# A change to a kernel

A Trainium2 kernel in Tile. Each change is traced through the code before it is run; then its result is given, and at the end why.

## The inputs

From the reference program:

~~~python
D_MODEL = 1024
BATCH = 1
SEQ = 2048
DEPTH = 1
DEC_BATCH = 8
DEC_SEQ = 4
PAST_LEN = 16384
PAGE_SIZE = 128
CHUNK = 128
A_WIDTH = D_MODEL // 2
A_GROUPS = 4
A_GDIM = A_WIDTH // A_GROUPS
POOL_WINDOWS = (2, 4, 8, 16)
B_GROUPS = len(POOL_WINDOWS)
B_WIDTH = D_MODEL // 4
B_GDIM = B_WIDTH // B_GROUPS
POOL_STATE = max(POOL_WINDOWS) - 1
MEM_LEN = 256
C_HEADS = 4
C_WIDTH = D_MODEL // 4
C_HEAD_DIM = C_WIDTH // C_HEADS
N_BRANCH = 3
D_IN = 2 * A_WIDTH + B_WIDTH + C_WIDTH + N_BRANCH * D_MODEL
D_FF = ((8 * D_MODEL // 3) + 127) // 128 * 128
CONV_W = 3
EPS = 1e-6
kernel_name = "hybrid_gmlp_pool_memxattn_decoder_step"
_drawn_inputs = setup_inputs
def setup_inputs(seed: int = 0) -> dict:
    key = jax.random.key(seed)
    ks = jax.random.split(key, 29)
    f32 = jnp.float32
    def nrm(k, shape, scale=1.0):
        return jax.random.normal(k, shape, f32) * scale
    def gain(k, shape):
        return 1.0 + 0.05 * jax.random.normal(k, shape, f32)
    L = DEPTH
    return {
        'x_prompt': nrm(ks[0], (BATCH, SEQ, D_MODEL)),
        'x_sample': nrm(ks[1], (DEC_BATCH, DEC_SEQ, D_MODEL)),
        'mem_prompt': nrm(ks[2], (BATCH, MEM_LEN, D_MODEL)),
        'cache_mem_k': nrm(ks[3], (L, DEC_BATCH, MEM_LEN, C_HEADS, C_HEAD_DIM)),
        'cache_mem_v': nrm(ks[4], (L, DEC_BATCH, MEM_LEN, C_HEADS, C_HEAD_DIM)),
        'state_pool': nrm(ks[5], (L, DEC_BATCH, POOL_STATE, B_WIDTH)),
        'state_conv': nrm(ks[6], (L, DEC_BATCH, CONV_W - 1, D_FF)),
        'norm_mix_pre': gain(ks[7], (L, D_MODEL)),
        'norm_mix_post': gain(ks[8], (L, D_MODEL)),
        'norm_ffn_pre': gain(ks[9], (L, D_MODEL)),
        'norm_ffn_post': gain(ks[10], (L, D_MODEL)),
        'w_in': nrm(ks[11], (L, D_MODEL, D_IN), D_MODEL ** -0.5),
        'b_gate': nrm(ks[12], (L, N_BRANCH * D_MODEL), 0.01),
        'gmlp_ln_g': gain(ks[13], (L, A_WIDTH)),
        'gmlp_ln_b': nrm(ks[14], (L, A_WIDTH), 0.01),
        'w_spatial': nrm(ks[15], (L, A_GROUPS, CHUNK, CHUNK), CHUNK ** -0.5),
        'b_spatial': gain(ks[16], (L, A_GROUPS, CHUNK)),
        'w_pool': nrm(ks[17], (L, B_GROUPS, B_GDIM, B_GDIM), B_GDIM ** -0.5),
        'pool_scale': gain(ks[18], (L, B_WIDTH)),
        'mem_norm': gain(ks[19], (L, D_MODEL)),
        'w_mem_kv': nrm(ks[20], (L, D_MODEL, 2 * C_WIDTH), D_MODEL ** -0.5),
        'w_branch_a': nrm(ks[21], (L, A_WIDTH, D_MODEL), A_WIDTH ** -0.5),
        'w_branch_b': nrm(ks[22], (L, B_WIDTH, D_MODEL), B_WIDTH ** -0.5),
        'w_branch_c': nrm(ks[23], (L, C_WIDTH, D_MODEL), C_WIDTH ** -0.5),
        'w_out': nrm(ks[24], (L, D_MODEL, D_MODEL), D_MODEL ** -0.5),
        'w_up': nrm(ks[25], (L, D_MODEL, 2 * D_FF), D_MODEL ** -0.5),
        'conv_w': nrm(ks[26], (L, CONV_W, D_FF), CONV_W ** -0.5),
        'conv_b': nrm(ks[27], (L, D_FF), 0.01),
        'w_down': nrm(ks[28], (L, D_FF, D_MODEL), D_FF ** -0.5),
    }
def setup_inputs(seed=0):
    import zlib
    import numpy as np
    out = dict(_drawn_inputs(seed))
    spreads = {}
    factors = {'b_gate': 8.0, 'gmlp_ln_b': 6.026, 'conv_b': 8.0}
    for name, (base, spread) in spreads.items():
        noise = np.random.default_rng([zlib.crc32(name.encode()), seed]).standard_normal(out[name].shape)
        drawn = base * np.exp(spread * noise) if base else spread * noise
        out[name] = __import__('jax').numpy.asarray(drawn.astype(out[name].dtype))
    for name, factor in factors.items():
        out[name] = (out[name] * factor).astype(out[name].dtype)
    return out
~~~

## The kernel

This version passes the check below. Parts that the changes do not touch are left out, as marked.

~~~python
from contextlib import ExitStack
from functools import partial
import concourse.bass as bass
import concourse.tile as tile
from concourse import mybir
from concourse.masks import make_identity
from concourse._compat import with_exitstack
F32 = mybir.dt.float32
F32R = mybir.dt.float32r
AF = mybir.ActivationFunctionType
ALU = mybir.AluOpType
AX = mybir.AxisListType
P = 128
D = 1024
SEQ = 2048
NB = 4
TB = 512
NTT = 4
NS = 32
SB = 1
AW = 512
BW = 256
M = 256
DFF = 2816
NF = DFF // P
EPS = 1e-6
PSTATE = 15
NTB = TB + NS
NFM = 2 * P + NS
FSB = 1024
GRP = 2
def subs_of(n):
    k = -(-n // 512)
    step = n // k
    return [(i * step, step) for i in range(k)]
@with_exitstack
def decoder_step(ctx: ExitStack, tc: tile.TileContext, A: dict, O: dict):
    nc = tc.nc
    V, S, G, T, DMA = nc.vector, nc.scalar, nc.gpsimd, nc.tensor, nc.sync
    PS = bass.MemoryType.PSUM
    ctx.enter_context(nc.allow_non_contiguous_dma(reason="weight column blocks"))
    perm = ctx.enter_context(tc.tile_pool(name="perm", bufs=1))
    big = ctx.enter_context(tc.tile_pool(name="big", bufs=6))
    rawp = ctx.enter_context(tc.tile_pool(name="rawp", bufs=2))
    ring = ctx.enter_context(tc.tile_pool(name="ring", bufs=3))
    stat = ctx.enter_context(tc.tile_pool(name="stat", bufs=4))
    w4 = ctx.enter_context(tc.tile_pool(name="w4", bufs=4))
    psm = ctx.enter_context(tc.tile_pool(name="psm", bufs=5, space=PS))
    pst = ctx.enter_context(tc.tile_pool(name="pst", bufs=3, space=PS))
    hdp = ctx.enter_context(tc.tile_pool(name="hdp", bufs=1, space=bass.MemoryType.DRAM))
    def mm():
        return psm.tile([P, 512], F32, name="mm", tag="mm")
    def tp():
        return pst.tile([P, 512], F32, name="tp", tag="tp")
    hd = [hdp.tile([P, D], F32, name=f"hd{i}") for i in range(SEQ // P)]
    hds = hdp.tile([NS, D], F32, name="hds")
    x2 = A["x_prompt"].rearrange("b t d -> (b t) d")
    xs2 = A["x_sample"].rearrange("b t d -> (b t) d")
    w_in = A["w_in"][0].rearrange("(k p) c -> p k c", p=P)
# ... lines 60 to 65 left out
    ident = perm.tile([P, P], F32, name="ident")
    make_identity(nc, ident)
    mhalf = perm.tile([P, 1], F32, name="mhalf")
    G.memset(mhalf, -0.5)
    def load_raw(*parts):
        r = rawp.tile([P, 2048], F32, name="raw", tag="raw")
        o = 0
        views = []
        for ap in parts:
            n = ap.shape[1] * ap.shape[2]
            v = r[:, o:o + n].rearrange("p (a b) -> p a b", a=ap.shape[1])
            DMA.dma_start(v, ap)
            views.append(v)
            o += n
        return r, views
    def split_unit(src):
        a, b = src.shape[1], src.shape[2]
        u = ring.tile([P, 2, 1024], F32R, name="u", tag="u")
        uv = u.rearrange("p s (a b) -> p s a b", a=a)
        S.copy(uv[:, 0], src)
        V.tensor_tensor(uv[:, 1], src, uv[:, 0].bitcast(F32), ALU.subtract)
        return uv
    def pair_units(ap):
        _, (v,) = load_raw(ap)
        return lambda i: split_unit(v[:, :, i * P:(i + 1) * P])
    def xk(halves, k, hl, c0, n):
        per = halves[0].shape[2]
        return halves[k // per][:, hl, k % per, c0:c0 + n]
    def mtile(ps, u, xT, c0, n, ks=range(8)):
        ks = list(ks)
        for i, k in enumerate(ks):
            T.matmul(ps, lhsT=u[:, 0, k], rhs=xk(xT, k, 0, c0, n), start=i == 0, stop=False)
            T.matmul(ps, lhsT=u[:, 0, k], rhs=xk(xT, k, 1, c0, n), start=False, stop=False)
            T.matmul(ps, lhsT=u[:, 1, k], rhs=xk(xT, k, 0, c0, n), start=False, stop=i == len(ks) - 1)
    def tok_mm(ps, lh, ll, wh, wl, first, last):
        T.matmul(ps, lhsT=lh, rhs=wh, start=first, stop=False)
        T.matmul(ps, lhsT=lh, rhs=wl, start=False, stop=False)
        T.matmul(ps, lhsT=ll, rhs=wh, start=False, stop=last)
    def rstd_of(ss, n, scale):
        r = stat.tile([P, 1], F32, name="rs", tag="rs")
        G.tensor_scalar(r[:n], ss, scale, EPS, ALU.mult, ALU.add)
        r2 = stat.tile([P, 1], F32, name="rs2", tag="rs2")
        G.tensor_tensor(r2[:n], r[:n], mhalf[:n], ALU.pow)
        return r2[:n]
    def row_bcast(pool, src, name, tag=None):
        t = pool.tile([P, src.shape[-1]], F32, name=name, tag=tag or name)
        DMA.dma_start(t, src.partition_broadcast(P) if len(src.shape) == 1 else src.broadcast_to([P, src.shape[-1]]))
        return t
    def row_rstd(y, n):
        ss2 = stat.tile([P, 2], F32, name="ss2", tag="ss2")
        for ch in range(2):
            jk = tp()
            S.activation(jk[:n], y[:, ch * 512:(ch + 1) * 512], AF.Square, accum_out=ss2[:n, ch:ch + 1])
        return rstd2(ss2, n)
    def rstd2(ss2, n):
        ss = stat.tile([P, 1], F32, name="ss", tag="ss")
        G.tensor_tensor(ss[:n], ss2[:n, 0:1], ss2[:n, 1:2], ALU.add)
        return rstd_of(ss[:n], n, 1.0 / D)
    def norm_transpose(src, n, grow, dst, c0, loaded=False):
        if loaded:
            xt = src
        else:
            xt = w4.tile([P, D], F32, name="xt", tag="w4")
            DMA.dma_start(xt[:n], src)
        r = row_rstd(xt[:n], n)
        V.scalar_tensor_tensor(xt[:n], xt[:n], r, grow[:n], ALU.mult, ALU.mult)
        per = dst[0].shape[2]
        for q in range(2):
            t = tp()
            for i in range(4):
                k = 4 * q + i
                T.transpose(t[:, i * n:(i + 1) * n], xt[:n, k * P:(k + 1) * P], ident[:n, :n])
            for h in range(4 // per):
                d = dst[(4 * q) // per + h]
                tv = t[:, h * per * n:(h + 1) * per * n].rearrange("p (k c) -> p k c", c=n)
                S.copy(d[:, 0, :, c0:c0 + n], tv)
                V.tensor_tensor(d[:, 1, :, c0:c0 + n], tv, d[:, 0, :, c0:c0 + n].bitcast(F32), ALU.subtract)
    def w3(ps, wh, wl, xh, xl, first, last):
        T.matmul(ps, lhsT=wh, rhs=xh, start=first, stop=False)
        T.matmul(ps, lhsT=wh, rhs=xl, start=False, stop=False)
        T.matmul(ps, lhsT=wl, rhs=xh, start=False, stop=last)
    def back_rows(fm, c0, n):
        rows = w4.tile([P, D], F32, name="rows", tag="w4")
        for q in range(2):
            t = tp()
            for i in range(4):
                T.transpose(t[:n, i * P:(i + 1) * P], fm[:, 4 * q + i, c0:c0 + n], ident)
            S.copy(rows[:n, q * 512:(q + 1) * 512], t[:n])
        return rows
    def finish(y, n, grow, rsrc, dst, eng, rr=None):
        if rr is None:
            rr = w4.tile([P, D], F32, name="rr", tag="w4")
        DMA.dma_start(rr[:n], rsrc)
        r = row_rstd(y, n)
        V.scalar_tensor_tensor(y, y, r, grow[:n], ALU.mult, ALU.mult)
        eng.tensor_tensor(y, y, rr[:n], ALU.add)
        DMA.dma_start(dst, y)
    vecs = perm.tile([P, 114], F32, name="vecs")
    vb = perm.tile([P, 24], F32, name="vb")
    carry = perm.tile([P, 2, NF], F32, name="carry")
    G.memset(carry, 0.0)
    scT = perm.tile([P, 16, NF], F32, name="scT")
    def stage_h(s):
        fpre = row_bcast(w4, A["norm_ffn_pre"], "fpre", tag="w4")
        hT = [big.tile([P, 2, 2, FSB + NS], F32R, name="hT", tag="half") for _ in range(4)]
        for ti in range(FSB // P):
            norm_transpose(hd[s * (FSB // P) + ti], P, fpre, hT, ti * P)
        if s == 1:
            norm_transpose(hds, NS, fpre, hT, FSB)
        return hT
    with ExitStack() as mctx:
        mc = mctx.enter_context(tc.tile_pool(name="mc", bufs=1, reuse_waits="tile"))
        w2 = mctx.enter_context(tc.tile_pool(name="w2", bufs=10, reuse_waits="tile"))
        ep = mctx.enter_context(tc.tile_pool(name="ep", bufs=1, reuse_waits="tile"))
        kT = mc.tile([P, 2, 2, M], F32R, name="kT")
        Vm = mc.tile([P, 2, M], F32, name="Vm")
        def new_half():
            return big.tile([P, 2, 4, NTB], F32R, name="half", tag="half")
        def stage_x(b):
            xT = [new_half(), new_half()]
            for tt in range(NTT):
                r0 = b * TB + tt * P
                norm_transpose(x_first if r0 == 0 else x2[r0:r0 + P], P, pre_row, xT, tt * P, r0 == 0)
            if b == SB:
                norm_transpose(xs2, NS, pre_row, xT, TB)
            return xT
        C = {}
        def stage_consts():
            vl = w4.tile([P, D], F32, name="vl", tag="w4")
            DMA.dma_start(vl[0:24, 0:P], A["b_gate"][0].rearrange("(r p) -> r p", p=P))
            DMA.dma_start(vl[24:90, 0:P], A["conv_w"][0].rearrange("k (f p) -> (k f) p", p=P))
            DMA.dma_start(vl[90:112, 0:P], A["conv_b"][0].rearrange("(r p) -> r p", p=P))
            DMA.dma_start(vl[112:114, 0:P], A["pool_scale"][0].rearrange("(r p) -> r p", p=P))
            t = tp()
            T.transpose(t[:, 0:114], vl[:114, 0:P], ident[:114, :114])
            V.tensor_copy(vecs, t[:, 0:114])
            V.tensor_scalar(vb, t[:, 0:24], 0.5, None, ALU.mult)
            st = A["state_conv"].rearrange("l b j (f p) -> (l b j f) p", p=P)
            sl_ = w4.tile([P, D], F32, name="stc", tag="w4")
            t = tp()
            for i, (r0, rn) in enumerate(((0, 128), (128, 128), (256, 96))):
                DMA.dma_start(sl_[:rn, i * P:(i + 1) * P], st[r0:r0 + rn])
                T.transpose(t[:, r0:r0 + rn], sl_[:rn, i * P:(i + 1) * P], ident[:rn, :rn])
            V.tensor_copy(scT.rearrange("p r f -> p (r f)"), t[:, 0:352])
            lng = row_bcast(mc, A["gmlp_ln_g"], "lng")
            lnb = row_bcast(mc, A["gmlp_ln_b"], "lnb")
            bsp = mc.tile([P, 4, P], F32, name="bsp")
            DMA.dma_start(bsp, A["b_spatial"].rearrange("o g t -> o (g t)").broadcast_to([P, 4 * P]).rearrange("p (g t) -> p g t", g=4))
            wsT = mc.tile([P, 4, P], F32, name="wsT")
            wsn = w4.tile([P, D], F32, name="wsn", tag="w4")
            wv = wsn[:, 0:512].rearrange("p (g s) -> p g s", g=4)
            DMA.dma_start(wv, A["w_spatial"][0].rearrange("g t s -> t g s"))
            G.affine_select(out=wv, in_=wv, compare_op=ALU.is_ge, fill=0.0, base=0,
                            pattern=[[0, 4], [-1, P]], channel_multiplier=1)
            t = tp()
            for g in range(4):
                T.transpose(t[:, g * P:(g + 1) * P], wv[:, g], ident)
            V.tensor_copy(wsT.rearrange("p g t -> p (g t)"), t)
            wbd = mc.tile([NS, 4, NS], F32, name="wbd")
            wbn = w4.tile([P, D], F32, name="wbn", tag="w4")
            wbv = wbn[:NS, 0:4 * NS].rearrange("p (g s) -> p g s", g=4)
            G.memset(wbv, 0.0)
            for b in range(8):
                DMA.dma_start(wbv[4 * b:4 * b + 4, :, 4 * b:4 * b + 4],
                              A["w_spatial"][0][:, 0:4, 0:4].rearrange("g t s -> t g s"))
            G.affine_select(out=wbv, in_=wbv, compare_op=ALU.is_ge, fill=0.0, base=0,
                            pattern=[[0, 4], [-1, NS]], channel_multiplier=1)
            t = tp()
            for g in range(4):
                T.transpose(t[:NS, g * NS:(g + 1) * NS], wbv[:, g], ident[:NS, :NS])
            V.tensor_copy(wbd.rearrange("p g t -> p (g t)"), t[:NS, 0:4 * NS])
            wpb = mc.tile([P, 2, P], F32, name="wpb")
            G.memset(wpb, 0.0)
            for g in range(4):
                r = (g % 2) * 64
                DMA.dma_start(wpb[r:r + 64, g // 2, r:r + 64], A["w_pool"][0, g])
            icnt = mc.tile([P, 2, PSTATE], F32, name="icnt")
            DMA.dma_start(icnt, A["icnt"])
            hal = mc.tile([P, 2, PSTATE], F32, name="hal")
            G.memset(hal, 0.0)
            post_row = row_bcast(mc, A["norm_mix_post"], "post_row")
            C.update(lng=lng, lnb=lnb, bsp=bsp, wsT=wsT, wbd=wbd, wpb=wpb, icnt=icnt, hal=hal, post_row=post_row)
        def stage_mem():
            mrow = row_bcast(w4, A["mem_norm"], "mrow", tag="w4")
            memT = big.tile([P, 8, M], F32, name="memT", tag="half")
            for mt in range(2):
                xn = w4.tile([P, D], F32, name="xt", tag="w4")
# ... lines 253 to 273 left out
            km = w4.tile([P, D], F32, name="km", tag="w4")
# ... lines 275 to 287 left out
        def win3(ap, nb):
            return ap.rearrange("p (b l) -> p b l", b=nb)
        def pool_mean(E, i, nb, L, out, first):
            def w2v():
                s = w2.tile([P, NTB], F32, name="s", tag="w2")
                return win3(s[:, 0:nb * L], nb)
            Tn = L - PSTATE
            s = w2v()
            if i == 0:
                V.tensor_tensor(s[:, :, 13:L], E[:, :, 13:L], E[:, :, 12:L - 1], ALU.add)
                s2 = w2v()
                V.tensor_tensor(s2[64:, :, 15:L], s[64:, :, 15:L], s[64:, :, 13:L - 2], ALU.add)
                lo, hi, wl, wh = s, s2, 2, 4
            else:
                V.tensor_tensor(s[:, :, 1:L], E[:, :, 1:L], E[:, :, 0:L - 1], ALU.add)
                s4 = w2v()
                V.tensor_tensor(s4[:, :, 3:L], s[:, :, 3:L], s[:, :, 1:L - 2], ALU.add)
                s8 = s
                V.tensor_tensor(s8[:, :, 7:L], s4[:, :, 7:L], s4[:, :, 3:L - 4], ALU.add)
                V.tensor_tensor(s4[64:, :, 15:L], s8[64:, :, 15:L], s8[64:, :, 7:L - 8], ALU.add)
                lo, hi, wl, wh = s8, s4, 8, 16
            for (a, z, sw, w) in ((0, 64, lo, wl), (64, P, hi, wh)):
                V.scalar_tensor_tensor(out[a:z], sw[a:z, :, 15:L], 1.0 / w, E[a:z, :, 15:L],
                                       ALU.mult, ALU.subtract)
                if first:
                    V.tensor_tensor(out[a:z, 0, 0:15], sw[a:z, 0, 15:30], C["icnt"][a:z, i], ALU.mult)
                    V.tensor_tensor(out[a:z, 0, 0:15], out[a:z, 0, 0:15], E[a:z, 0, 15:30], ALU.subtract)
        def mixer(b, xT):
            smp = b == SB
            n_all = NTB if smp else TB
            subs = subs_of(n_all)
            tts = [(tt * P, P) for tt in range(NTT)] + ([(TB, NS)] if smp else [])
            psv = [mm() for _ in tts]
            for kh in range(2):
                _, (wr,) = load_raw(w_in[:, 4 * kh:4 * kh + 4, AW:2 * AW])
                for kq in range(2):
                    u = split_unit(wr[:, 2 * kq:2 * kq + 2])
                    for ti, (c0, n) in enumerate(tts):
                        for k in range(2):
                            kk = 4 * kh + 2 * kq + k
                            tok_mm(psv[ti][:n], xk(xT, kk, 0, c0, n), xk(xT, kk, 1, c0, n),
                                   u[:, 0, k], u[:, 1, k], kk == 0, kk == 7)
            if b == 0:
                stage_consts()
            vns = []
            for ti, (c0, n) in enumerate(tts):
                vg = w2.tile([P, NTB], F32, name="vg", tag="w2")
                vv = vg[:n, 0:AW]
                S.activation(vv, psv[ti][:n], AF.Gelu_apprx_tanh)
                bs = stat.tile([P, 6], F32, name="bs", tag="bs")
                V.bn_stats(bs[:n], vv)
                ba = stat.tile([P, 2], F32, name="ba", tag="ba")
                V.bn_aggr(ba[:n], bs[:n])
                r = rstd_of(ba[:n, 1:2], n, 1.0)
                V.scalar_tensor_tensor(vv, vv, ba[:n, 0:1], C["lng"][:n], ALU.subtract, ALU.mult)
                V.scalar_tensor_tensor(vv, vv, r, C["lnb"][:n], ALU.mult, ALU.add)
                vns.append(vg)
                if c0 == TB:
                    DMA.dma_start(O["new_gmlp_v"].rearrange("l b t c -> (l b t) c"), vv)
            brA, brB = new_half(), new_half()
            pu = pair_units(w_in[:, :, 2 * AW:2 * AW + BW])
            pooled = []
            if smp:
                spn = w4.tile([P, D], F32, name="spn", tag="w4")
                DMA.dma_start(spn[:120, 0:BW], A["state_pool"].rearrange("l b s c -> (l b s) c"))
                DMA.dma_start(O["new_pool_sample"][0][:, 0:11], A["state_pool"][0][:, 4:15])
                nps = w4.tile([P, D], F32, name="nps", tag="w4")
            if b == NB - 1:
                npp = w4.tile([P, D], F32, name="npp", tag="w4")
            for i in range(2):
                u = pu(i)
                E = w2.tile([P, NTB], F32, name="E", tag="w2")[:, 0:PSTATE + TB]
                V.tensor_copy(E[:, 0:PSTATE], C["hal"][:, i])
                if smp:
                    Es = ep.tile([P, 8 * 19], F32, name="Es")
# ... lines 363 to 366 left out
                for (c0, n) in subs:
                    ps = mm()
                    mtile(ps[:, :n], u, xT, c0, n)
                    e = min(c0 + n, TB)
                    S.copy(E[:, PSTATE + c0:PSTATE + e], ps[:, 0:e - c0])
                    if smp and e < c0 + n:
                        V.tensor_copy(Es3[:, :, 15:19], win3(ps[:, e - c0:n], 8))
                V.tensor_copy(C["hal"][:, i], E[:, TB:TB + PSTATE])
                po = w2.tile([P, NTB], F32, name="po", tag="w2")
                pool_mean(win3(E, 1), i, 1, PSTATE + TB, win3(po[:, 0:TB], 1), b == 0)
                if smp:
                    pool_mean(Es3, i, 8, 19, win3(po[:, TB:NTB], 8), False)
                    t = tp()
                    sc = w2.tile([P, NTB], F32, name="sc", tag="w2")
# ... lines 381 to 400 left out
            qq = big.tile([P, 2, 2, NTB], F32R, name="qq", tag="half")
            qT = []
            if smp:
                sw = big.tile([P, 4352], F32, name="sw", tag="half")
# ... lines 405 to 424 left out
            for ti in range(NTT):
# ... lines 426 to 433 left out
                nm = stat.tile([P, 2, 2], F32, name="nm", tag="nm")
                sm = stat.tile([P, 4], F32, name="sm", tag="sm")
                pr = w4.tile([P, 4, M], F32, name="pr", tag="w4")
# ... lines 437 to 445 left out
                pT = w4.tile([P, 4, 2, P], F32, name="pT", tag="w4")
# ... lines 447 to 465 left out
            for gp in range(2):
                pu = pair_units(w_in[:, :, gp * 256:gp * 256 + 256])
                for gi in range(2):
                    g = 2 * gp + gi
                    u = pu(gi)
                    ug = w2.tile([P, NTB], F32, name="ug", tag="w2")
# ... lines 472 to 479 left out
                    av = w2.tile([P, NTB], F32, name="av", tag="w2")
# ... lines 481 to 496 left out
            for jp in range(4):
                c = slice(jp * 256, jp * 256 + 256)
                gates = {}
                for i in range(3):
                    pu = pair_units(w_in[:, :, 1536 + i * D + jp * 256:1536 + i * D + jp * 256 + 256])
                    for jj in range(2):
                        j = 2 * jp + jj
                        u = pu(jj)
                        gt = w2.tile([P, NTB], F32, name="gt", tag="w2")
                        for (c0, n) in subs:
                            ps = mm()
                            mtile(ps[:, :n], u, xT, c0, n)
                            S.activation(gt[:, c0:c0 + n], ps[:, :n], AF.Tanh,
                                         bias=vb[:, i * 8 + j:i * 8 + j + 1], scale=0.5)
                        gates[i, jj] = gt
                r, _ = load_raw(w_a[:, :, c], w_b[:, :, c], w_c[:, :, c])
                rv = r.rearrange("p (k c) -> p k c", k=8)
                for jj in range(2):
# ... lines 515 to 517 left out
                    for (c0, n) in subs:
                        for gt, ks in ((g0, range(4)), (g1, range(4, 6)), (g2, range(6, 8))):
                            ps = mm()
                            mtile(ps[:, :n], u, [brA, brB], c0, n, ks)
                            V.scalar_tensor_tensor(gt[:, c0:c0 + n], gt[:, c0:c0 + n], 1.0, ps[:, :n],
                                                   ALU.add, ALU.mult)
                    V.tensor_tensor(g0[:, 0:n_all], g0[:, 0:n_all], g1[:, 0:n_all], ALU.add)
                    V.tensor_tensor(g0[:, 0:n_all], g0[:, 0:n_all], g2[:, 0:n_all], ALU.add)
                    hi = mg[j // 4][:, 0, j % 4, 0:n_all]
                    S.activation(hi, g0[:, 0:n_all], AF.Copy, scale=0.5)
                    V.scalar_tensor_tensor(mg[j // 4][:, 1, j % 4, 0:n_all], g0[:, 0:n_all], 0.5,
                                           hi.bitcast(F32), ALU.mult, ALU.subtract)
            return mg
        def outproj(b, mg):
            smp = b == SB
            nt = NTT - 2 if smp else NTT
            if b < NB - 1:
                mix = big.tile([P, 4352], F32, name="mix", tag="half")
                mixv = [[mix[:, ti * D + ch * 512:ti * D + (ch + 1) * 512] for ti in range(nt)] for ch in range(2)]
            else:
                mixv = [[w2.tile([P, NTB], F32, name="mixh", tag="w2")[:, 0:512] for _ in range(nt)] for _ in range(2)]
            if smp:
                mixF = mix[:, 2 * D:2 * D + 8 * NFM].rearrange("p (m c) -> p m c", m=8)
            ss2 = [stat.tile([P, 2], F32, name="ss2", tag="ss2") for _ in range(nt)]
            for ch in range(2):
                pso = [mm() for _ in range(nt)]
                if smp:
                    psf = [mm(), mm(), mm(), tp()]
                for kh in range(2):
                    _, (wr,) = load_raw(w_out[:, 4 * kh:4 * kh + 4, ch * 512:(ch + 1) * 512])
                    for kq in range(2):
                        u = split_unit(wr[:, 2 * kq:2 * kq + 2])
                        for k in range(2):
                            kk = 4 * kh + 2 * kq + k
                            for ti in range(nt):
                                tok_mm(pso[ti], xk(mg, kk, 0, ti * P, P), xk(mg, kk, 1, ti * P, P),
                                       u[:, 0, k], u[:, 1, k], kk == 0, kk == 7)
                            if smp:
                                for m in range(4):
                                    w3(psf[m][:, 0:NFM], u[:, 0, k, m * P:(m + 1) * P], u[:, 1, k, m * P:(m + 1) * P],
                                       xk(mg, kk, 0, 2 * P, NFM), xk(mg, kk, 1, 2 * P, NFM), kk == 0, kk == 7)
                for ti in range(nt):
                    S.activation(mixv[ch][ti], pso[ti], AF.Square, accum_out=ss2[ti][:, ch:ch + 1])
                    S.copy(mixv[ch][ti], pso[ti])
                if smp:
                    for m in range(4):
                        (V.tensor_copy if m % 2 else S.copy)(mixF[:, 4 * ch + m], psf[m][:, 0:NFM])
            for ti in range(nt):
                xr = w4.tile([P, D], F32, name="xr", tag="w4")
                DMA.dma_start(xr, x2[b * TB + ti * P:b * TB + (ti + 1) * P])
                r = rstd2(ss2[ti], P)
                for ch in range(2):
                    m_, cs = mixv[ch][ti], slice(ch * 512, (ch + 1) * 512)
                    V.scalar_tensor_tensor(m_, m_, r, C["post_row"][:, cs], ALU.mult, ALU.mult)
                    V.tensor_tensor(m_, m_, xr[:, cs], ALU.add)
                    DMA.dma_start(hd[b * NTT + ti][:, cs], m_)
            if smp:
                for g, n in ((0, P), (1, P), (2, NS)):
                    r0 = b * TB + (2 + g) * P
                    mS = back_rows(mixF, g * P, n)
                    finish(mS[:n], n, C["post_row"], x2[r0:r0 + P] if n == P else xs2,
                           hd[b * NTT + 2 + g] if n == P else hds, V)
        def sample_attn(sw, brB):
            ck = A["cache_mem_k"][0].rearrange("b (a p) h d -> b p a (h d)", p=P)
# ... lines 582 to 597 left out
            nm = stat.tile([P, 1], F32, name="nm1", tag="nm1")
            sm = stat.tile([P, 1], F32, name="sm1", tag="sm1")
            V.tensor_reduce(nm, sc[:, 0:M], AX.X, ALU.max, negate=True)
            S.activation(pr, sc[:, 0:M], AF.Exp, bias=nm, accum_out=sm)
            V.reciprocal(sm, sm)
            V.tensor_scalar(pr, pr, sm, None, ALU.mult)
            t = tp()
            for mt in range(2):
# ... lines 606 to 617 left out
            for hp in range(2):
                for hh in range(2):
                    sl = slice(64 * hh, 64 * hh + 64)
                    hi = win3(brB[sl, 0, 2 + hp, TB:NTB], 8)
                    lo = win3(brB[sl, 1, 2 + hp, TB:NTB], 8)
                    S.copy(hi, aov[sl, :, hp, hh])
                    V.tensor_tensor(lo, aov[sl, :, hp, hh], hi.bitcast(F32), ALU.subtract)
        x_first = w4.tile([P, D], F32, name="xt", tag="w4")
        DMA.dma_start(x_first, x2[0:P])
        pre_row = row_bcast(mc, A["norm_mix_pre"], "pre_row")
        xT_next = stage_x(0)
        for b in range(NB):
            xT = xT_next
            mg = mixer(b, xT)
            if b + 1 < NB:
                xT_next = stage_x(b + 1)
            else:
                hT0 = stage_h(0)
            outproj(b, mg)
    with ExitStack() as fctx:
        fc = fctx.enter_context(tc.tile_pool(name="fc", bufs=1, reuse_waits="tile"))
        ap_ = fctx.enter_context(tc.tile_pool(name="ap", bufs=6, reuse_waits="tile"))
        cp = fctx.enter_context(tc.tile_pool(name="cp", bufs=1, reuse_waits="tile"))
        fpost = row_bcast(fc, A["norm_ffn_post"], "fpost")
        def cw(k, f):
            return vecs[:, 24 + k * NF + f:25 + k * NF + f]
        def conv_out():
            cf = scT.rearrange("p r f -> p (r f)")
            o2 = O["new_conv_sample"].rearrange("l b j (f p) -> (l b j f) p", p=P)
            t = tp()
            ob = w4.tile([P, D], F32, name="ob", tag="w4")
            for i, (r0, rn) in enumerate(((0, 128), (128, 128), (256, 96))):
                T.transpose(t[:rn, i * P:(i + 1) * P], cf[:, r0:r0 + rn], ident)
                V.tensor_copy(ob[:rn, i * P:(i + 1) * P], t[:rn, i * P:(i + 1) * P])
                DMA.dma_start(o2[r0:r0 + rn], ob[:rn, i * P:(i + 1) * P])
            T.transpose(t[:2 * NF, 3 * P:4 * P], carry.rearrange("p j f -> p (j f)"), ident)
            V.tensor_copy(ob[:2 * NF, 3 * P:4 * P], t[:2 * NF, 3 * P:4 * P])
            DMA.dma_start(O["new_conv_prompt"].rearrange("l b j (f p) -> (l b j f) p", p=P),
                          ob[:2 * NF, 3 * P:4 * P])
        def ffn(s, hT, pending):
            smp = s == 1
            n_all = FSB + NS if smp else FSB
            subs = subs_of(n_all)
            ntt = FSB // P
            tts = [(i * P, P) for i in range(ntt)] + ([(FSB, NS)] if smp else [])
            Yb = [big.tile([P, 4352], F32, name="Y", tag="half") for _ in range(2)]
            nt = ntt - 2 if smp else ntt
            Y = [Yb[ti // 4][:, (ti % 4) * D:(ti % 4 + 1) * D] for ti in range(nt)]
            if smp:
                Yf = Yb[1][:, 2 * D:2 * D + 8 * NFM].rearrange("p (m c) -> p m c", m=8)
            ng = NF // GRP
            def up(gidx):
                c = gidx * GRP * P
                gu = pair_units(w_up[:, :, c:c + 256])
                uu = pair_units(w_up[:, :, DFF + c:DFF + c + 256])
                acts = []
                for jj in range(GRP):
                    f = gidx * GRP + jj
                    gE = cp.tile([P, 2 + FSB], F32, name="gE", tag="gE")
                    V.tensor_copy(gE[:, 0:2], carry[:, :, f])
                    if smp:
                        gS = cp.tile([P, 8, 6], F32, name="gS", tag="gS")
                        V.tensor_copy(gS[:, :, 0:2], scT[:, :, f].rearrange("p (b j) -> p b j", j=2))
                    u = gu(jj)
                    for (c0, n) in subs:
                        ps = mm()
                        mtile(ps[:, :n], u, hT, c0, n)
                        e = min(c0 + n, FSB)
                        S.copy(gE[:, 2 + c0:2 + e], ps[:, 0:e - c0])
                        if e < c0 + n:
                            S.copy(gS[:, :, 2:6], win3(ps[:, e - c0:n], 8))
                    V.tensor_copy(carry[:, :, f], gE[:, FSB:FSB + 2])
                    d = cp.tile([P, FSB + NS], F32, name="d", tag="d", bufs=2)
                    V.tensor_scalar(d[:, 0:FSB], gE[:, 0:FSB], cw(0, f), None, ALU.mult)
                    for k in (1, 2):
                        V.scalar_tensor_tensor(d[:, 0:FSB], gE[:, k:k + FSB], cw(k, f), d[:, 0:FSB], ALU.mult, ALU.add)
                    if smp:
                        ds = win3(d[:, FSB:FSB + NS], 8)
                        V.tensor_copy(scT[:, :, f].rearrange("p (b j) -> p b j", j=2), gS[:, :, 4:6])
                        V.tensor_scalar(ds, gS[:, :, 0:4], cw(0, f), None, ALU.mult)
                        for k in (1, 2):
                            V.scalar_tensor_tensor(ds, gS[:, :, k:k + 4], cw(k, f), ds, ALU.mult, ALU.add)
                    S.activation(d[:, 0:n_all], d[:, 0:n_all], AF.Gelu_apprx_tanh, bias=vecs[:, 90 + f:91 + f])
                    u = uu(jj)
                    for (c0, n) in subs:
                        ps = mm()
                        mtile(ps[:, :n], u, hT, c0, n)
                        V.tensor_tensor(d[:, c0:c0 + n], d[:, c0:c0 + n], ps[:, :n], ALU.mult)
                    ah = ap_.tile([P, FSB + NS], F32R, name="ah", tag="a")
                    al = ap_.tile([P, FSB + NS], F32R, name="al", tag="a")
                    S.copy(ah[:, 0:n_all], d[:, 0:n_all])
                    V.tensor_tensor(al[:, 0:n_all], d[:, 0:n_all], ah[:, 0:n_all].bitcast(F32), ALU.subtract)
                    acts.append((ah, al))
                return acts
            def down(gidx, acts):
                _, (wr,) = load_raw(w_down[:, gidx * GRP:(gidx + 1) * GRP])
                us = [split_unit(wr[:, j:j + 1]) for j in range(GRP)]
                def put(yd, ps):
                    if gidx == 0:
                        S.copy(yd, ps)
                    else:
                        V.tensor_tensor(yd, yd, ps, ALU.add)
                last = gidx == ng - 1
                if smp:
                    for m in range(8):
                        ps = mm()
                        for j in range(GRP):
                            ah, al = acts[j]
                            mc_ = slice(m * P, (m + 1) * P)
                            w3(ps[:, 0:NFM], us[j][:, 0, 0, mc_], us[j][:, 1, 0, mc_],
                               ah[:, nt * P:n_all], al[:, nt * P:n_all], j == 0, j == GRP - 1)
                        put(Yf[:, m], ps[:, 0:NFM])
                    if last:
                        for g, n in ((0, P), (1, P), (2, NS)):
                            r0 = s * FSB + (nt + g) * P
                            yr = back_rows(Yf, g * P, n)
                            finish(yr[:n], n, fpost, hd[s * ntt + nt + g] if n == P else hds,
                                   O["y_prompt"][0, r0:r0 + P] if n == P else O["y_sample"].rearrange("b t d -> (b t) d"), G)
                for ti in range(nt):
                    for ch in range(2):
                        ps = mm()
                        cc = slice(ch * 512, (ch + 1) * 512)
                        for j in range(GRP):
                            ah, al = acts[j]
                            tok_mm(ps, ah[:, ti * P:(ti + 1) * P], al[:, ti * P:(ti + 1) * P],
                                   us[j][:, 0, 0, cc], us[j][:, 1, 0, cc], j == 0, j == GRP - 1)
                        put(Y[ti][:, cc], ps)
                    if last:
                        r0 = s * FSB + ti * P
                        fin = partial(finish, Y[ti], P, fpost, hd[s * ntt + ti], O["y_prompt"][0, r0:r0 + P],
                                      G if smp and ti < 3 else V,
                                      ap_.tile([P, FSB + NS], F32, name="rra", tag="a")[:, 0:D] if smp and ti in (4, 5) else None)
                        if s + 1 < SEQ // FSB:
                            later.append(fin)
                        else:
                            fin()
            later = []
            prev = up(0)
            for fin in pending:
                fin()
            for gidx in range(1, ng):
                cur = up(gidx)
                if gidx == ng - 1:
                    hT_next = stage_h(s + 1) if s + 1 < SEQ // FSB else None
                    if smp:
                        conv_out()
                down(gidx - 1, prev)
                prev = cur
            down(ng - 1, prev)
            return hT_next, later
        hT, pending = hT0, []
        for s in range(SEQ // FSB):
            hT, pending = ffn(s, hT, pending)
_INS = ["x_prompt", "x_sample", "mem_prompt", "cache_mem_k", "cache_mem_v", "state_pool", "state_conv",
        "norm_mix_pre", "norm_mix_post", "norm_ffn_pre", "norm_ffn_post", "w_in", "b_gate", "gmlp_ln_g",
        "gmlp_ln_b", "w_spatial", "b_spatial", "w_pool", "pool_scale", "mem_norm", "w_mem_kv", "w_branch_a",
        "w_branch_b", "w_branch_c", "w_out", "w_up", "conv_w", "conv_b", "w_down"]
_OUTS = [("y_prompt", (1, 2048, 1024)), ("y_sample", (8, 4, 1024)), ("new_mem_k", (1, 1, 256, 4, 64)),
# ... lines 776 to 778 left out
def kernel(**inputs):
    import numpy as _np
    import concourse.bacc as _bacc
    from concourse.bass_utils import run_bass_kernel_spmd as _run
    nc = _bacc.Bacc("TRN2", target_bir_lowering=False, num_devices=1)
    arrays, ins, outs = {}, {}, {}
    for name in _INS:
        a = _np.ascontiguousarray(inputs[name])
        arrays[f"in_{name}"] = a
        ins[name] = nc.dram_tensor(f"in_{name}", a.shape, mybir.dt.from_np(a.dtype), kind="ExternalInput").ap()
# ... lines 789 to 793 left out
    ins["icnt"] = nc.dram_tensor("icnt", icnt.shape, F32, kind="ExternalInput").ap()
    for name, shape in _OUTS:
        outs[name] = nc.dram_tensor(f"out_{name}", shape, F32, kind="ExternalOutput").ap()
# ... lines 797 to 801 left out
~~~

## The check

Each version is built for the chip and then run in the instruction-level simulator with its race detector on. The run must end, and the outputs must be finite and agree with the reference within bounds. A version can fail by a data race, a semaphore race, a deadlock, NaN or inf, wrong values, a read of memory that it has not written, or a refusal by the build. The simulator fills memory that was never written with NaN and refuses most reads of bytes that still belong to an earlier tile. Tile gives a tile its slot at its first write; tiles of one tag take their slots in the order in which the code first writes them, while other ready work may be reordered; a deadlock over slots is found when the kernel is built. The race detector takes semaphore waits and drains, with what follows from them, as order. Queue order serves between TensorE's matmuls and transposes, except in the row-tile case below; on another engine it does not order a compute instruction's write after an earlier compute instruction's read, whatever the distance. It also counts as data races, when nothing orders them, two engines on one PSUM bank and 32-partition quadrant, reads included; two matmuls from different row tiles of one tiling mode into one bank and quadrant; and two Pool instructions in which different Q7 cores both read or both write the same 16 partitions, the cores being counted from each operand's start partition. A wait on an engine's compute instruction covers its earlier compute instructions. Most reads of SBUF or PSUM bytes last written under another tensor's name are refused, padding included.

## Change 1, to the kernel above

~~~diff
--- before.py
+++ after.py
@@ -101,9 +101,9 @@
         T.matmul(ps, lhsT=lh, rhs=wh, start=first, stop=False)
         T.matmul(ps, lhsT=lh, rhs=wl, start=False, stop=False)
         T.matmul(ps, lhsT=ll, rhs=wh, start=False, stop=last)
-    def rstd_of(ss, n, scale):
+    def rstd_of(ms, n, more=0.0):
         r = stat.tile([P, 1], F32, name="rs", tag="rs")
-        G.tensor_scalar(r[:n], ss, scale, EPS, ALU.mult, ALU.add)
+        G.tensor_scalar(r[:n], ms, more, EPS, ALU.add, ALU.add)
         r2 = stat.tile([P, 1], F32, name="rs2", tag="rs2")
         G.tensor_tensor(r2[:n], r[:n], mhalf[:n], ALU.pow)
         return r2[:n]
@@ -115,20 +115,20 @@
         ss2 = stat.tile([P, 2], F32, name="ss2", tag="ss2")
         for ch in range(2):
             jk = tp()
-            S.activation(jk[:n], y[:, ch * 512:(ch + 1) * 512], AF.Square, accum_out=ss2[:n, ch:ch + 1])
+            S.activation(jk[:n], y[:, ch * 512:(ch + 1) * 512], AF.Square, scale=D ** -0.5,
+                         accum_out=ss2[:n, ch:ch + 1])
         return rstd2(ss2, n)
     def rstd2(ss2, n):
-        ss = stat.tile([P, 1], F32, name="ss", tag="ss")
-        G.tensor_tensor(ss[:n], ss2[:n, 0:1], ss2[:n, 1:2], ALU.add)
-        return rstd_of(ss[:n], n, 1.0 / D)
-    def norm_transpose(src, n, grow, dst, c0, loaded=False):
-        if loaded:
-            xt = src
-        else:
+        return rstd_of(ss2[:n, 0:1], n, ss2[:n, 1:2])
+    def norm_rows(src, n, grow, loaded=None):
+        xt = loaded
+        if xt is None:
             xt = w4.tile([P, D], F32, name="xt", tag="w4")
             DMA.dma_start(xt[:n], src)
         r = row_rstd(xt[:n], n)
         V.scalar_tensor_tensor(xt[:n], xt[:n], r, grow[:n], ALU.mult, ALU.mult)
+        return xt
+    def to_features(xt, n, dst, c0):
         per = dst[0].shape[2]
         for q in range(2):
             t = tp()
@@ -140,6 +140,19 @@
                 tv = t[:, h * per * n:(h + 1) * per * n].rearrange("p (k c) -> p k c", c=n)
                 S.copy(d[:, 0, :, c0:c0 + n], tv)
                 V.tensor_tensor(d[:, 1, :, c0:c0 + n], tv, d[:, 0, :, c0:c0 + n].bitcast(F32), ALU.subtract)
+    def norm_steps(items, grow, dst, ahead):
+        q = []
+        for src, n, c0, loaded in items:
+            q.append((norm_rows(src, n, grow, loaded), n, c0))
+            if len(q) > ahead:
+                xt, n_, c_ = q.pop(0)
+                to_features(xt, n_, dst, c_)
+                yield
+            elif len(q) == ahead:
+                yield
+        for xt, n_, c_ in q:
+            to_features(xt, n_, dst, c_)
+            yield
     def w3(ps, wh, wl, xh, xl, first, last):
         T.matmul(ps, lhsT=wh, rhs=xh, start=first, stop=False)
         T.matmul(ps, lhsT=wh, rhs=xl, start=False, stop=False)
@@ -168,11 +181,10 @@
     def stage_h(s):
         fpre = row_bcast(w4, A["norm_ffn_pre"], "fpre", tag="w4")
         hT = [big.tile([P, 2, 2, FSB + NS], F32R, name="hT", tag="half") for _ in range(4)]
-        for ti in range(FSB // P):
-            norm_transpose(hd[s * (FSB // P) + ti], P, fpre, hT, ti * P)
+        items = [(hd[s * (FSB // P) + ti], P, ti * P, None) for ti in range(FSB // P)]
         if s == 1:
-            norm_transpose(hds, NS, fpre, hT, FSB)
-        return hT
+            items.append((hds, NS, FSB, None))
+        return hT, norm_steps(items, fpre, hT, 2)
     with ExitStack() as mctx:
         mc = mctx.enter_context(tc.tile_pool(name="mc", bufs=1, reuse_waits="tile"))
         w2 = mctx.enter_context(tc.tile_pool(name="w2", bufs=10, reuse_waits="tile"))
@@ -183,12 +195,11 @@
             return big.tile([P, 2, 4, NTB], F32R, name="half", tag="half")
         def stage_x(b):
             xT = [new_half(), new_half()]
-            for tt in range(NTT):
-                r0 = b * TB + tt * P
-                norm_transpose(x_first if r0 == 0 else x2[r0:r0 + P], P, pre_row, xT, tt * P, r0 == 0)
+            items = [(x2[b * TB + tt * P:b * TB + (tt + 1) * P], P, tt * P, x_first if b + tt == 0 else None)
+                     for tt in range(NTT)]
             if b == SB:
-                norm_transpose(xs2, NS, pre_row, xT, TB)
-            return xT
+                items.append((xs2, NS, TB, None))
+            return xT, norm_steps(items, pre_row, xT, 2 if b else 0)
         C = {}
         def stage_consts():
             vl = w4.tile([P, D], F32, name="vl", tag="w4")
@@ -319,7 +330,7 @@
             tts = [(tt * P, P) for tt in range(NTT)] + ([(TB, NS)] if smp else [])
             psv = [mm() for _ in tts]
             for kh in range(2):
-                _, (wr,) = load_raw(w_in[:, 4 * kh:4 * kh + 4, AW:2 * AW])
+                _, (wr,) = v_first if b + kh == 0 else load_raw(w_in[:, 4 * kh:4 * kh + 4, AW:2 * AW])
                 for kq in range(2):
                     u = split_unit(wr[:, 2 * kq:2 * kq + 2])
                     for ti, (c0, n) in enumerate(tts):
@@ -338,7 +349,7 @@
                 V.bn_stats(bs[:n], vv)
                 ba = stat.tile([P, 2], F32, name="ba", tag="ba")
                 V.bn_aggr(ba[:n], bs[:n])
-                r = rstd_of(ba[:n, 1:2], n, 1.0)
+                r = rstd_of(ba[:n, 1:2], n)
                 V.scalar_tensor_tensor(vv, vv, ba[:n, 0:1], C["lng"][:n], ALU.subtract, ALU.mult)
                 V.scalar_tensor_tensor(vv, vv, r, C["lnb"][:n], ALU.mult, ALU.add)
                 vns.append(vg)
@@ -528,7 +539,7 @@
                     V.scalar_tensor_tensor(mg[j // 4][:, 1, j % 4, 0:n_all], g0[:, 0:n_all], 0.5,
                                            hi.bitcast(F32), ALU.mult, ALU.subtract)
             return mg
-        def outproj(b, mg):
+        def outproj(b, mg, steps):
             smp = b == SB
             nt = NTT - 2 if smp else NTT
             if b < NB - 1:
@@ -556,12 +567,16 @@
                                 for m in range(4):
                                     w3(psf[m][:, 0:NFM], u[:, 0, k, m * P:(m + 1) * P], u[:, 1, k, m * P:(m + 1) * P],
                                        xk(mg, kk, 0, 2 * P, NFM), xk(mg, kk, 1, 2 * P, NFM), kk == 0, kk == 7)
+                        next(steps, None)
                 for ti in range(nt):
-                    S.activation(mixv[ch][ti], pso[ti], AF.Square, accum_out=ss2[ti][:, ch:ch + 1])
+                    S.activation(mixv[ch][ti], pso[ti], AF.Square, scale=D ** -0.5,
+                                 accum_out=ss2[ti][:, ch:ch + 1])
                     S.copy(mixv[ch][ti], pso[ti])
                 if smp:
                     for m in range(4):
                         (V.tensor_copy if m % 2 else S.copy)(mixF[:, 4 * ch + m], psf[m][:, 0:NFM])
+            for _ in steps:
+                pass
             for ti in range(nt):
                 xr = w4.tile([P, D], F32, name="xr", tag="w4")
                 DMA.dma_start(xr, x2[b * TB + ti * P:b * TB + (ti + 1) * P])
@@ -625,15 +640,18 @@
         x_first = w4.tile([P, D], F32, name="xt", tag="w4")
         DMA.dma_start(x_first, x2[0:P])
         pre_row = row_bcast(mc, A["norm_mix_pre"], "pre_row")
-        xT_next = stage_x(0)
+        v_first = load_raw(w_in[:, 0:4, AW:2 * AW])
+        xT_next, steps = stage_x(0)
+        for _ in steps:
+            pass
         for b in range(NB):
             xT = xT_next
             mg = mixer(b, xT)
             if b + 1 < NB:
-                xT_next = stage_x(b + 1)
+                xT_next, steps = stage_x(b + 1)
             else:
-                hT0 = stage_h(0)
-            outproj(b, mg)
+                hT0, steps = stage_h(0)
+            outproj(b, mg, steps)
     with ExitStack() as fctx:
         fc = fctx.enter_context(tc.tile_pool(name="fc", bufs=1, reuse_waits="tile"))
         ap_ = fctx.enter_context(tc.tile_pool(name="ap", bufs=6, reuse_waits="tile"))
@@ -709,7 +727,7 @@
                     V.tensor_tensor(al[:, 0:n_all], d[:, 0:n_all], ah[:, 0:n_all].bitcast(F32), ALU.subtract)
                     acts.append((ah, al))
                 return acts
-            def down(gidx, acts):
+            def down(gidx, acts, steps):
                 _, (wr,) = load_raw(w_down[:, gidx * GRP:(gidx + 1) * GRP])
                 us = [split_unit(wr[:, j:j + 1]) for j in range(GRP)]
                 def put(yd, ps):
@@ -742,6 +760,7 @@
                             tok_mm(ps, ah[:, ti * P:(ti + 1) * P], al[:, ti * P:(ti + 1) * P],
                                    us[j][:, 0, 0, cc], us[j][:, 1, 0, cc], j == 0, j == GRP - 1)
                         put(Y[ti][:, cc], ps)
+                    next(steps, None)
                     if last:
                         r0 = s * FSB + ti * P
                         fin = partial(finish, Y[ti], P, fpost, hd[s * ntt + ti], O["y_prompt"][0, r0:r0 + P],
@@ -751,19 +770,22 @@
                             later.append(fin)
                         else:
                             fin()
-            later = []
+            later, hT_next, steps = [], None, iter(())
             prev = up(0)
             for fin in pending:
                 fin()
             for gidx in range(1, ng):
                 cur = up(gidx)
                 if gidx == ng - 1:
-                    hT_next = stage_h(s + 1) if s + 1 < SEQ // FSB else None
+                    if s + 1 < SEQ // FSB:
+                        hT_next, steps = stage_h(s + 1)
                     if smp:
                         conv_out()
-                down(gidx - 1, prev)
+                down(gidx - 1, prev, steps)
                 prev = cur
-            down(ng - 1, prev)
+            down(ng - 1, prev, steps)
+            for _ in steps:
+                pass
             return hT_next, later
         hT, pending = hT0, []
         for s in range(SEQ // FSB):
~~~

### Trace

1. The diff, in order.
 - `rstd_of(ms, n, more)`: Pool op `ms + more + EPS`, where `more` is 0.0 or a `[n,1]` operand; tags "rs" and "rs2".
 - `row_rstd`/`rstd2`: Square gets `scale=D ** -0.5`; the "ss" tile is gone; Pool reads both "ss2" columns at once.
 - `norm_transpose` is split into `norm_rows` (w4 "xt", "ss2", tp) and `to_features` (tp, big).
 - `norm_steps`: a generator that keeps `ahead` normalized tiles queued.
 - `stage_h` and `stage_x` return the tiles and a generator.
 - mixer: `v_first` replaces the first `load_raw`; the `rstd_of` call drops its 1.0.
 - outproj: `next(steps, None)` per `kq`, Square scaled, `for _ in steps` before the residual loop.
 - Top level: `v_first` is loaded, the first generator is drained, and steps are passed on.
 - down/ffn: `next(steps, None)` per `ti`, with a drain at the end.

2. Arithmetic. D ** -0.5 is 1/32, exact in fp32, and ACTIVATE computes func(scale*in + bias), so each accumulated half is sum(y²)/1024. `ms + more + EPS` is then the mean square plus EPS, as before. For bn_aggr, `ba[:n, 1:2] + 0.0 + EPS` is the variance plus EPS. All operands are SBUF tiles from `stat`, so Pool touches no PSUM. `jk` and `mixv` values change by the scale, but `jk` is never read and `mixv` is overwritten by `S.copy`. This closes.

3. `v_first`. It is the pair `(r, views)` with one view, and `_, (wr,) = v_first if ... else load_raw(...)` unpacks either pair. The slice `w_in[:, 0:4, AW:2 * AW]` equals the one at kh 0: 4*512 = 2048 columns. Of the two raw slots one is held and kh 1 takes the other; `stage_x` loads no raw. This closes.

4. Generator trips. With ahead=0 (b=0), each item is appended, popped, transposed and yielded. With ahead=2 and 4 items: next 1 normalizes items 0 and 1; next 2 normalizes 2 and transposes 0; next 3 normalizes 3 and transposes 1; next 4 transposes 2; next 5 transposes 3. With 5 items, next 4 normalizes item 4. With 8 items, next k normalizes item k for k = 2..7. Every item is emitted once and in order, and the drain completes the rest.

5. w4, 4 slots. Can the queue overflow it? The queue holds two tiles when `norm_rows` makes a third, and in `stage_h` `fpre` is the fourth. The following xt comes after `to_features` of the oldest. In outproj `xr`, `rows` and `rr` come after the drain; in ffn s=0 the finishes go to `later`. 3 + 1 = 4 fits.

6. big, 6 slots. In outproj(b<3), mg takes 2, xT_next 2 and mix 1. The xT halves are first written by `to_features` in next 2, before mix is written after the ch 0 loop, the old order. For b=3, hT takes 4 and mg 2, and mixh lives in w2. In ffn s=0, hT_next replaces the hT that `up(10)` read last, beside two Y tiles: 6. This closes.

7. PSUM. At the smp block pso (2) and psf (3) hold all 5 mm slots and psf[3] holds one tp of 3; `jk` and `t` rotate on the other two. The interleaved transposes write other banks, so their clearing of has_written bits stays out of the open groups. This closes.

8. stat, `bufs=4`, tag "ss2". Can `row_rstd` run while outproj holds its own statistics? Outproj makes `ss2 = [stat.tile(..., tag="ss2") for _ in range(nt)]`. These are first written after the ch 0 loop by `accum_out=ss2[ti][:, ch:ch + 1]`, written again after the ch 1 loop, and last read by `rstd2(ss2[ti], P)` after the drain. From ch 0's evacuation to the residual loop, nt slots are held. Each ch has kh 2 × kq 2 = 4 nexts.
 - b=0: stage_x(1) has 5 items; next 4 normalizes item 4, the last one, still in ch 0. nt=4 is written afterwards. No overlap.
 - b=1: 4 items, finished normalizing at next 3; nt=2.
 - b=2: 4 items, likewise finished at next 3.
 - b=3: `stage_h(0)` has 8 items. Nexts 1–4 normalize items 0–4. Then the four outproj ss2 tiles (nt=4) take all four slots. Next 5, in ch 1, normalizes item 5 and its `row_rstd` asks for a fifth "ss2". Items 6 and 7 follow at nexts 6 and 7.

9. Could reordering save this? Item 5's Square can wait while the ch 1 matmuls, which need only mg and w_out, go ahead and the ch 1 Squares finish `ss2[ti]`. A slot is freed only by the reader `G.tensor_scalar(r[:n], ms, more, ...)`, whose output `r` is a tile of tag "rs". Item 5's own "rs" comes earlier in the code, and tiles of one tag get their first write in code order. So item 5's "rs" must be written first; it needs item 5's "ss2"; that needs an outproj "ss2" released; that release needs outproj's "rs", which stands behind item 5's. The cycle closes with no alternative slot. In the version before, `stage_h(0)` had finished all its norms before outproj's ss2 were written, so the two sets never overlapped.

10. Remaining places. In ffn s=0, down(9) has 8 nexts and down(10) the rest, over 10 yields for 9 items. The finishes are deferred, so no "ss2" is held across them. hd[8..15] and hds were written by outproj 2, 3 and 1 through tracked tiles. For s=1, `steps` is `iter(())`. `pre_row` is used only within mctx, because each outproj drains. Parts of mixer are left out, but its tiles are not live in the outproj cycle.

11. Weighing. Arithmetic, unpacking, w4, big and PSUM close. One fault remains, and it holds on every schedule: at b=3, ch 1, five "ss2" tiles are wanted against `bufs=4`, and the "rs" order prevents an early release. A slot cycle of this kind is found when the kernel is built, ahead of any numerical result. The forecast is a deadlock over the stat slots.

Verdict before the run: it deadlocks (chance of passing: 4 in 100).

### Result

The version deadlocked.

~~~text
DeadlockException: Deadlock detected!
Tile xt_10458 (needed by I-10459, InstDMACopy from kernel.py::127) is waiting for a slot of tag 'w4' of pool 'w4' (bufs=4); all of that tag's slots are held by fpre_10112, xt_10273, xt_10330, xt_10401.
Tile ss2_10403 (needed by I-10405, InstActivation from kernel.py::118) is waiting for a slot of tag 'ss2' (without tag= or offset=, a tile's tag is its name) of pool 'stat' (bufs=4); all of that tag's slots are held by ss2_10126, ss2_10127, ss2_10128, ss2_10129.
Tile u_10871 (needed by I-10872, InstTensorCopy from kernel.py::85) is waiting for a slot of tag 'u' (without tag= or offset=, a tile's tag is its name) of pool 'ring' (bufs=3); all of that tag's slots are held by u_10688, u_10749, u_10810.
Tile raw_10932 (needed by I-10933, InstDMACopy from kernel.py::77) is waiting for a slot of tag 'raw' (without tag= or offset=, a tile's tag is its name) of pool 'rawp' (bufs=2); all of that tag's slots are held by raw_10684, raw_10930.
If the tiles on a line above must be live at the same time, raise bufs= for their tag or give some of them another tag.
  line 819, in kernel: with tile.TileContext(nc) as tc:
~~~

## Trying a fix

Steps 8 and 9 found this fault. The holders ss2_10126 to ss2_10129 are outproj's four statistics; ss2_10403, wanted by the `row_rstd` Square, is item 5's. The waiting xt_10458 follows from it. Outproj's long-lived tiles need slots apart from those of `row_rstd`.

~~~diff
--- before.py
+++ after.py
@@ -550,5 +550,5 @@
             if smp:
                 mixF = mix[:, 2 * D:2 * D + 8 * NFM].rearrange("p (m c) -> p m c", m=8)
-            ss2 = [stat.tile([P, 2], F32, name="ss2", tag="ss2") for _ in range(nt)]
+            ss2 = [stat.tile([P, 2], F32, name="oss", tag="oss") for _ in range(nt)]
             for ch in range(2):
                 pso = [mm() for _ in range(nt)]
~~~

Tag "oss" has four slots for at most four outproj tiles, and each "ss2" in `row_rstd` is released by its own Pool read before the next is needed. In code order w4 peaks at four, big at six, and the tp demand fits three. The new tag adds four small slots, while the change removed tag "ss" with four, so space should hold. The remaining risk is a fault in the interleaving that the deadlock hid, or one in left-out lines. Chance of passing: 88 in 100.

The patched version passed the check.

The pass confirms that the slot cycle is gone and that no second fault stood behind it under the check; the patched version was not run on a chip. The patch cures the fault for the check. It adds no order and keeps the whole interleaving and every other part of the change. It gives up only four small slots in `stat`.

## Why change 1 failed

The deciding rule is the stated one that tiles of one tag are first written in the order in which the code writes them: the Pool read that would free an outproj "ss2" first writes an "rs" tile, and item 5's "rs" stands ahead of it. Before the change, `stage_h(0)` emitted all its norms ahead of `outproj`, so every "ss2" of a norm came before outproj's four.

On a chip. The build stops while the instructions are being ordered, so no program exists and nothing reaches a chip.

The trace in hindsight. Step 8 decided it, by counting the nexts of ch 0 and placing item 5 at next 5, and step 9 closed the cycle through the "rs" order, which the message does not print but the code supports. Step 5's w4 count of four stands: w4 fills only because item 5 is stuck, not through a shortage of its own. The deadlock settled step 8 for b=3. It left the arithmetic, PSUM and big-slot steps untested, since the build stopped first; the pass of the patched version, which keeps those parts, bears them out.

To carry over. When work that allocates from a rotating tag is interleaved into a region that already holds tiles of that tag until after the interleaved work drains, count held plus new tiles for every caller, including the one with the most items, and check whether the freeing read itself needs a tag whose earlier tile is blocked.
